# A change to a kernel

A Trainium2 kernel in Tile. Each change is traced through the code before it is run; then its result is given, and at the end why.

## The inputs

From the reference program:

~~~python
D_MODEL = 1024
BATCH = 1
SEQ = 2048
DEPTH = 1
CTX_LEN = 256
GRID_W = 64
RET_HEADS = 4
RET_DK = 128
RET_DV = 128
RET_CHUNK = 128
RET_W = RET_HEADS * RET_DV
RET_SCALE = RET_DK ** -0.5
ATT_HEADS = 8
ATT_KV_HEADS = 2
ATT_GROUP = ATT_HEADS // ATT_KV_HEADS
ATT_HD = 64
ATT_W = ATT_HEADS * ATT_HD
ATT_SCALE = ATT_HD ** -0.5
Q_BLOCK = 128
MIX_W = RET_W + ATT_W
D_FF = 4 * D_MODEL
ROPE_BASE = 10000.0
EPS = 1e-6
RQ_OFF = 0
RK_OFF = RQ_OFF + RET_HEADS * RET_DK
RV_OFF = RK_OFF + RET_HEADS * RET_DK
RG_OFF = RV_OFF + RET_W
AQ_OFF = RG_OFF + RET_W
AK_OFF = AQ_OFF + ATT_W
AV_OFF = AK_OFF + ATT_KV_HEADS * ATT_HD
D_IN = AV_OFF + ATT_KV_HEADS * ATT_HD
SPLIT_IDX = [RK_OFF, RV_OFF, RG_OFF, AQ_OFF, AK_OFF, AV_OFF]
kernel_name = "hybrid_retention_gqa_dit_layer"
_drawn_inputs = setup_inputs
def setup_inputs(seed: int = 0) -> dict:
    key = jax.random.key(seed)
    ks = jax.random.split(key, 17)
    f32 = jnp.float32
    nrm = lambda k, shape, s: jax.random.normal(k, shape, f32) * s
    base_rate = -(5.0 + jnp.arange(RET_HEADS, dtype=f32)) * np.float32(np.log(2.0))
    return {
        "x": nrm(ks[0], (BATCH, SEQ, D_MODEL), 1.0),
        "c": nrm(ks[1], (BATCH, D_MODEL), 1.0),
        "ctx": nrm(ks[2], (BATCH, CTX_LEN, D_MODEL), 1.0),
        "c_ctx": nrm(ks[3], (D_MODEL,), 1.0),
        "w_mod": nrm(ks[4], (DEPTH, D_MODEL, 6 * D_MODEL), 0.01),
        "b_mod": nrm(ks[5], (DEPTH, 6 * D_MODEL), 0.02),
        "norm1_g": 1.0 + nrm(ks[6], (DEPTH, D_MODEL), 0.02),
        "norm2_g": 1.0 + nrm(ks[7], (DEPTH, D_MODEL), 0.02),
        "w_in": nrm(ks[8], (DEPTH, D_MODEL, D_IN), D_MODEL ** -0.5),
        "w_out": nrm(ks[9], (DEPTH, MIX_W, D_MODEL), MIX_W ** -0.5),
        "ret_log_rate": base_rate[None, None, :] + nrm(ks[10], (DEPTH, 2, RET_HEADS), 0.05),
        "ret_gn_g": 1.0 + nrm(ks[11], (DEPTH, RET_W), 0.02),
        "q_norm_g": 1.0 + nrm(ks[12], (DEPTH, ATT_HD), 0.02),
        "k_norm_g": 1.0 + nrm(ks[13], (DEPTH, ATT_HD), 0.02),
        "w_ff1": nrm(ks[14], (DEPTH, D_MODEL, D_FF), D_MODEL ** -0.5),
        "w_ff2": nrm(ks[15], (DEPTH, D_FF, D_MODEL), D_FF ** -0.5),
        "final_norm_g": 1.0 + nrm(ks[16], (D_MODEL,), 0.02),
    }
def setup_inputs(seed=0):
    import zlib
    import numpy as np
    out = dict(_drawn_inputs(seed))
    spreads = {}
    factors = {'ctx': 4.538,
     'c_ctx': 7.475,
     'norm1_g': 8.0,
     'norm2_g': 8.0,
     'ret_gn_g': 8.0,
     'q_norm_g': 8.0,
     'k_norm_g': 8.0,
     'final_norm_g': 2.86}
    for name, (base, spread) in spreads.items():
        noise = np.random.default_rng([zlib.crc32(name.encode()), seed]).standard_normal(out[name].shape)
        drawn = base * np.exp(spread * noise) if base else spread * noise
        out[name] = jnp.asarray(drawn.astype(out[name].dtype))
    for name, factor in factors.items():
        out[name] = (out[name] * factor).astype(out[name].dtype)
    return out
~~~

## The kernel

This version passes the check below. Parts that the changes do not touch are left out, as marked.

~~~python
import math
from contextlib import ExitStack
import numpy as np
import concourse.bass as bass
import concourse.tile as tile
from concourse import mybir
from concourse._compat import with_exitstack
from concourse.masks import make_identity
F32 = mybir.dt.float32
F32R = mybir.dt.float32r
F16 = mybir.dt.float16
BF16 = mybir.dt.bfloat16
I32 = mybir.dt.int32
AF = mybir.ActivationFunctionType
ALU = mybir.AluOpType
AX = mybir.AxisListType
PSUM = bass.MemoryType.PSUM
DRAM = bass.MemoryType.DRAM
P = 128
D = 1024
KT = D // P
SEQ = 2048
CTX = 256
NT = SEQ // P
NC = CTX // P
NK = NT + NC
H = 4
CH = 128
HD = 64
DFF = 4096
EPS = 1e-6
RSC = 128.0 ** -0.5
PSHIFT = 8
VW = 2 * HD + 1
POOL_PAIRS = (1, 4, 7)
C_RQ, C_RK, C_RV, C_RG, C_AQ, C_AKV = 0, 512, 1024, 1536, 2048, 2560
def f32(ap):
    return ap.bitcast(F32)
def bc(ap, shape):
    return ap.to_broadcast(shape)
@with_exitstack
def layer_kernel(ctx: ExitStack, tc: tile.TileContext, a: dict, out: bass.AP):
    nc = tc.nc
    mm = nc.tensor.matmul
    const = ctx.enter_context(tc.tile_pool(name="const", bufs=1, reuse_waits="tile"))
    dram = ctx.enter_context(tc.tile_pool(name="dram", bufs=1, space=DRAM))
    ident = const.tile([P, P], F32, name="ident")
    make_identity(nc, ident)
    def split(hi, lo, src, eng=None):
        nc.scalar.activation(hi, src, AF.Copy)
        (eng or nc.vector).tensor_tensor(lo, src, f32(hi), op=ALU.subtract)
    def rsqrt(pool, src, n, scale, tag):
        v = pool.tile([P, n], F32, name=f"rv_{tag}", tag=f"rv_{tag}")
        y = pool.tile([P, n], F32, name=f"ry_{tag}", tag=f"ry_{tag}")
        z = pool.tile([P, n], F32, name=f"rz_{tag}", tag=f"rz_{tag}")
# ... lines 56 to 65 left out
    def scratch(name, n, shape):
        return [dram.tile(shape, F32, name=f"{name}{i}", tag=f"{name}{i}") for i in range(n)]
# ... lines 68 to 73 left out
    av_d = dram.tile([P, 2, NK, HD], F32, name="av", tag="av")
    ret_d = scratch("ret", NT, [P, 512])
    att_d = scratch("att", NT, [P, 512])
    vm_d = dram.tile([P], F32, name="vm", tag="vm")
    h2_d = scratch("h2", NT, [P, KT, P])
    x1_d = scratch("x1", NT, [P, D])
    mod_d = [dram.tile([2, 2048], F32, name=f"mod{r}", tag=f"mod{r}") for r in range(3)]
    a1 = const.tile([P, 2, KT], F32, name="a1")
    s1 = const.tile([P, 2, KT], F32, name="s1")
    a2 = const.tile([P, KT], F32, name="a2")
    s2 = const.tile([P, KT], F32, name="s2")
    keep = ctx.enter_context(ExitStack())
    kp = keep.enter_context(tc.tile_pool(name="kp", bufs=1, reuse_waits="tile"))
    ks = kp.tile([P, 2, NK * P], F32R, name="ks")
    wv = kp.tile([P, 2, NK, VW + 1], F16, name="wv")
    inv = kp.tile([P, 1], F32, name="inv")
    dT, tf, tb = (kp.tile([P, 4, P], F32, name=n) for n in ("dT", "tf", "tb"))
    kd = kp.tile([P, 2, 4], F32, name="kd")
    cd = kp.tile([P, 2, 4], F32, name="cd")
    with ExitStack() as st:
        xp = st.enter_context(tc.tile_pool(name="xp", bufs=4, reuse_waits="tile"))
        tp = st.enter_context(tc.tile_pool(name="tp", bufs=2, reuse_waits="tile"))
        hp = st.enter_context(tc.tile_pool(name="hp", bufs=6, reuse_waits="tile"))
        wp = st.enter_context(tc.tile_pool(name="wp", bufs=6, reuse_waits="tile"))
        sg = st.enter_context(tc.tile_pool(name="sg", bufs=3, reuse_waits="tile"))
        op = st.enter_context(tc.tile_pool(name="op", bufs=2, reuse_waits="tile"))
        sm = st.enter_context(tc.tile_pool(name="sm", bufs=3, reuse_waits="tile"))
        one = st.enter_context(tc.tile_pool(name="one", bufs=1, reuse_waits="tile"))
        psM = st.enter_context(tc.tile_pool(name="psM", bufs=1, space=PSUM, reuse_waits="tile"))
        psT = st.enter_context(tc.tile_pool(name="psT", bufs=2, space=PSUM, reuse_waits="tile"))
        psO = st.enter_context(tc.tile_pool(name="psO", bufs=5, space=PSUM, reuse_waits="tile"))
        cc = one.tile([P, KT, 2], F32, name="cc")
        nc.sync.dma_start(cc, a["cc"])
        cs = one.tile([P, KT, 2], F32, name="cs")
        nc.scalar.activation(cs, cc, AF.Silu)
        cst = one.tile([P, KT, 2, 16], F32, name="cst")
        nc.vector.tensor_copy(cst, bc(cs.unsqueeze(3), [P, KT, 2, 16]))
        n1 = one.tile([P, KT], F32, name="n1")
        n2 = one.tile([P, KT], F32, name="n2")
        nc.sync.dma_start(n1, a["n1"])
        nc.sync.dma_start(n2, a["n2"])
        def modulation(r):
            b = one.tile([P, 512], F32, name=f"mb{r}", tag="mb")
            ps = psM.tile([P, 512], F32, name=f"mps{r}", tag="mps")
# ... lines 118 to 120 left out
            for kt in range(KT):
                for j2 in range(2):
                    w = sg.tile([P, 2, 512], F32, name="wst", tag="wst", bufs=4)
# ... lines 124 to 143 left out
        def columns(rows, name):
            n = sum(r.shape[0] for r in rows)
            t = one.tile([32, P], F32, name=f"cr_{name}", tag="cr")
            at = 0
            for r in rows:
                nc.scalar.dma_start(t[at : at + r.shape[0], :], r)
                at += r.shape[0]
            ps = psM.tile([P, 512], F32, name=f"cp_{name}", tag="mps")
            nc.tensor.transpose(ps[:, :n], t[:n, :], ident[:n, :n])
            return ps
        GROUPS = [[("c", 0), ("c", 1)] + [("l", i) for i in range(4)]]
        GROUPS += [[("l", i) for i in range(4, 10)], [("l", i) for i in range(10, 16)]]
        def load_x(tiles):
            res = []
            ss = sm.tile([P, 6], F32, name="ss", tag="ss")
            for n, (kind, i) in enumerate(tiles):
                x = xp.tile([P, D], F32, name=f"x_{kind}{i}", tag="x", bufs=6)
                src = a["ctx"] if kind == "c" else a["x"]
                nc.sync.dma_start(x, src[0, i * P : (i + 1) * P, :])
                junk = tp.tile([P, D], BF16, name="junk", tag="junk", bufs=1)
# ... lines 164 to 169 left out
        def make_h(tiles, xs):
            hs = []
            for (kind, i), x in zip(tiles, xs):
                c = 1 if kind == "c" else 0
                hi = hp.tile([P, KT, P], F32R, name=f"hi_{kind}{i}", tag="hhi")
                lo = hp.tile([P, KT, P], F32R, name=f"lo_{kind}{i}", tag="hlo")
                for q in range(2):
                    k0 = q * 4
                    ps = psT.tile([P, 4, P], F32, name="psx", tag="psx")
                    for k in range(4):
                        nc.tensor.transpose(ps[:, k, :], x[:, (k0 + k) * P : (k0 + k + 1) * P], ident)
                    t = tp.tile([P, 4, P], F32, name="t", tag="t")
# ... lines 182 to 190 left out
        def load_w(col, width):
            res = []
            for k in range(0, KT, 2):
                w = sg.tile([P, 2, 512], F32, name="wst", tag="wst", bufs=4)
                src = a["w_in"][0, k * P : (k + 2) * P, col : col + width]
                nc.sync.dma_start(w[:, :, :width], src.rearrange("(k p) n -> p k n", p=P))
                hi = wp.tile([P, 2, 512], F32R, name="whi", tag="whi")
                lo = wp.tile([P, 2, 512], F32R, name="wlo", tag="wlo")
                split(hi[:, :, :width], lo[:, :, :width], w[:, :, :width])
                res.append((hi, lo))
            return res
        g2 = one.tile([P, 2, 2, HD], F32, name="g2")
        nc.scalar.dma_start(g2.rearrange("p a b c -> p (a b c)"), a["qkg"].partition_broadcast(P))
        gnb = one.tile([P, 512], F32, name="gnb")
        nc.scalar.dma_start(gnb, a["ret_gn_g"][0].partition_broadcast(P))
        def rope(dst, x, c, s, h, d, add_eng):
            hd = d // 2
            t1 = op.tile([P, 512], F32, name="t1", tag="t1")
            t2 = op.tile([P, 512], F32, name="t2", tag="t2")
# ... lines 210 to 219 left out
        def head_norm(x, ps, h, tag):
            sq = tp.tile([P, 512], F32, name="sq", tag="junk", bufs=1)
            v = sq[:, : h * HD]
            nc.scalar.activation(v, ps, AF.Square)
            ss = sm.tile([P, h], F32, name=f"hs_{tag}", tag=f"hs_{tag}")
            nc.vector.tensor_reduce(ss, v.rearrange("p (h d) -> p h d", h=h), axis=AX.X, op=ALU.add)
            return rsqrt(sm, ss, h, 1.0 / HD, tag)
        def att_tables(i):
            b = op.tile([P, 2, HD], F32, name="atb", tag="atb")
            nc.scalar.dma_start(b, a["att_cs"][i * P : (i + 1) * P])
            t = op.tile([P, 2, 2, HD], F32, name="att", tag="att")
            nc.gpsimd.tensor_tensor(t, g2, bc(b.unsqueeze(1), [P, 2, 2, HD]), op=ALU.mult)
            return t
        def ret_tables(i):
            b = op.tile([P, 2, P], F32, name="rtb", tag="rtb")
            nc.scalar.dma_start(b, a["ret_cs"][i * P : (i + 1) * P])
            return b
        later = []
        def post(col, kind, i, ps):
            row = i if kind == "c" else i + NC
            if col == C_RQ or col == C_RK:
                x = op.tile([P, 512], F32, name="xs", tag="xs")
# ... lines 242 to 246 left out
                y = op.tile([P, 512], F32, name="ys", tag="ys")
# ... lines 248 to 258 left out
                def turn(y=y, dst=qt_d[i] if col == C_RQ else kt_d[i]):
                    pt = psT.tile([P, 4, P], F32, name="psx", tag="psx")
                    for h in range(H):
                        nc.tensor.transpose(pt[:, h], y[:, h * P : (h + 1) * P], ident)
                    z = op.tile([P, 4, P], F32, name="zs", tag="xs")
                    nc.scalar.activation(z, pt, AF.Copy)
                    nc.sync.dma_start(dst.rearrange("p (h t) -> p h t", h=H), z)
                later.append(turn)
            elif col == C_RV:
                x = op.tile([P, 512], F32, name="xs", tag="xs")
                nc.scalar.activation(x, ps, AF.Copy)
                nc.sync.dma_start(rv_d[row], x)
            elif col == C_RG:
                x = op.tile([P, 512], F32, name="xs", tag="xs")
                nc.scalar.activation(x, ps, AF.Silu)
                y = op.tile([P, 512], F32, name="ys", tag="ys")
                nc.gpsimd.tensor_tensor(y, x, gnb, op=ALU.mult)
                nc.sync.dma_start(rg_d[i], y)
            elif col == C_AQ:
                x = op.tile([P, 512], F32, name="xs", tag="xs")
# ... lines 279 to 282 left out
                y = op.tile([P, 512], F32, name="ys", tag="ys")
# ... lines 284 to 286 left out
                def turn(y=y):
                    pt = psT.tile([P, 4, P], F32, name="psx", tag="psx")
                    for j in range(4):
                        nc.tensor.transpose(pt[:, j], y[:, j * P : (j + 1) * P], ident)
                    qh = op.tile([P, 4, P], F32R, name="qh", tag="t1")
                    nc.scalar.activation(qh, pt, AF.Copy)
                    ql = op.tile([P, 4, P], F32, name="ql", tag="t2")
                    nc.vector.tensor_tensor(ql, pt, f32(qh), op=ALU.subtract)
                    nc.sync.dma_start(aq_d[i][:, 0], f32(qh))
                    nc.sync.dma_start(aq_d[i][:, 1], ql)
                later.append(turn)
            else:
                x = op.tile([P, 512], F32, name="xs", tag="xs")
# ... lines 300 to 303 left out
                kn = op.tile([P, 2, 2, HD], F32, name="kn", tag="kn")
# ... lines 305 to 311 left out
                kh = op.tile([P, 2, HD], F32R, name="kh", tag="kh")
                nc.scalar.activation(kh, y3, AF.Copy)
                nc.vector.tensor_tensor(kn[:, :, 1], y3, f32(kh), op=ALU.subtract)
                def turn(kn=kn):
                    pt = psT.tile([P, 4, P], F32, name="psx", tag="psx")
                    for g in range(2):
                        nc.tensor.transpose(pt[:, g], kn[:, g].rearrange("p a b -> p (a b)"), ident)
                    nc.vector.tensor_copy(ks[:, :, row * P : (row + 1) * P], pt[:, :2])
                later.append(turn)
        def value_parts():
            x = {}
            def load():
                nc.vector.memset(wv[:, :, :, HD : HD + 1], 1.0)
                for i in range(3):
                    x[i] = xp.tile([P, 2, 6, HD], F32, name="vn", tag="x", bufs=6)
                    nc.sync.dma_start(x[i], av_d[:, :, 6 * i : 6 * i + 6])
            def greatest():
                m = sm.tile([P, 4], F32, name="vm", tag="vm", bufs=1)
                for i in range(3):
                    v = x[i].rearrange("p g k d -> p (g k d)")
                    nc.vector.tensor_reduce(
                        m[:, i : i + 1], v, axis=AX.X, op=ALU.max, apply_absolute_value=True
                    )
                nc.vector.tensor_reduce(m[:, 3:], m[:, :3], axis=AX.X, op=ALU.max)
                nc.sync.dma_start(vm_d, m[:, 3:])
                x["m"] = xp.tile([P, P], F32, name="vma", tag="x", bufs=6)
                nc.sync.dma_start(x["m"], vm_d.partition_broadcast(P))
            def scale():
                e = sm.tile([P, 1], F32, name="ve", tag="ve", bufs=1)
                nc.vector.tensor_reduce(e, x["m"], axis=AX.X, op=ALU.max)
                nc.vector.tensor_scalar_max(e, e, 1e-30)
                nc.vector.tensor_single_scalar(e.bitcast(I32), e.bitcast(I32), 0x7F800000, op=ALU.bitwise_and)
                x["s"] = sm.tile([P, 1], F32, name="vsc", tag="vsc", bufs=1)
                nc.vector.reciprocal(x["s"], e)
                nc.vector.tensor_scalar_mul(x["s"], x["s"], 8192.0)
                nc.vector.tensor_scalar_mul(inv, e, 2.0**-13)
            def parts(i):
                w, v = wv[:, :, 6 * i : 6 * i + 6], x[i]
                nc.vector.tensor_scalar_mul(v, v, x["s"])
                nc.scalar.activation(w[:, :, :, :HD], v, AF.Copy)
                nc.vector.tensor_tensor(w[:, :, :, HD + 1 : VW], v, w[:, :, :, :HD], op=ALU.subtract)
            return [load, greatest, scale] + [lambda i=i: parts(i) for i in range(3)]
        def decay_tables():
            x = {}
            def load():
                x["rel"] = xp.tile([P, 4, P], F32, name="rel", tag="x", bufs=6)
                nc.sync.dma_start(x["rel"], a["rel"])
                w = x["w"] = xp.tile([P, D], F32, name="dw", tag="x", bufs=6)
                nc.sync.dma_start(w[:, :8], a["ret_log_rate"][0].rearrange("a b -> (a b)").partition_broadcast(P))
                nc.sync.dma_start(w[:, 8:10], a["pos"])
# ... lines 362 to 382 left out
            def tables(h):
                rel, lg = x["rel"], x["lg"]
                tmp = x["w"][:, 128 * (h + 1) : 128 * (h + 2)]
                nc.vector.tensor_scalar_mul(tmp, rel[:, 0], lg[:, h : h + 1])
                nc.vector.scalar_tensor_tensor(
                    tmp, rel[:, 1], lg[:, 4 + h : 5 + h], tmp, op0=ALU.mult, op1=ALU.add
                )
                nc.scalar.activation(dT[:, h], tmp, AF.Exp)
                nc.vector.tensor_tensor(dT[:, h], dT[:, h], ident, op=ALU.add)
                nc.scalar.activation(tf[:, h], rel[:, 2], AF.Exp, scale=lg[:, h : h + 1])
                nc.scalar.activation(tb[:, h], rel[:, 3], AF.Exp, scale=lg[:, 4 + h : 5 + h])
            def rest():
                lg, pos = x["lg"], x["w"][:, 8:10]
                nc.scalar.activation(kd[:, 0], lg[:, 0:4], AF.Exp, scale=pos[:, 0:1])
                nc.scalar.activation(kd[:, 1], lg[:, 4:8], AF.Exp, scale=pos[:, 1:2])
                nc.scalar.activation(cd.rearrange("p a b -> p (a b)"), lg, AF.Exp, scale=128.0)
            return [load, rates] + [lambda h=h: tables(h) for h in range(4)] + [rest]
        CHUNKS = [(C_AKV, 256), (C_AQ, 512), (C_RK, 512), (C_RV, 512), (C_RQ, 512), (C_RG, 512)]
        PLAN = [CHUNKS] * 3
# ... lines 402 to 413 left out
        for n, (g, c) in enumerate(todo):
# ... lines 415 to 427 left out
            for m, ((kind, i), (hi, lo)) in enumerate(zip(GROUPS[g], hs)):
                if not (kind == "c" and col in (C_RQ, C_RG, C_AQ)):
                    ps = psO.tile([P, 512], F32, name="pso", tag="pso")
# ... lines 431 to 460 left out
    with ExitStack() as st:
        qp = st.enter_context(tc.tile_pool(name="qp", bufs=3, reuse_waits="tile"))
        sm = st.enter_context(tc.tile_pool(name="sm2", bufs=4, reuse_waits="tile"))
        op = st.enter_context(tc.tile_pool(name="op2", bufs=2, reuse_waits="tile"))
        vp = st.enter_context(tc.tile_pool(name="vp", bufs=1, reuse_waits="tile"))
        pp = st.enter_context(tc.tile_pool(name="pp", bufs=3, reuse_waits="tile"))
        psX = st.enter_context(tc.tile_pool(name="psX", bufs=1, space=PSUM, reuse_waits="tile"))
        psS = st.enter_context(tc.tile_pool(name="psS", bufs=2, space=PSUM, reuse_waits="tile"))
        psV = st.enter_context(tc.tile_pool(name="psV", bufs=1, space=PSUM, reuse_waits="tile"))
        ks2 = vp.tile([P, 2, NK * P], F32R, name="ks2")
        unit = vp.tile([P, 1], F32, name="unit")
        nc.vector.tensor_tensor(unit, ident[:, 64:65], ident[:, 96:97], op=ALU.add)
        shift = vp.tile([P, 1], F32, name="shift")
        nc.vector.memset(shift, PSHIFT * math.log(2.0))
        zeros = vp.tile([P, P], F16, name="zeros")
        nc.vector.memset(zeros, 0.0)
        mts = [vp.tile([P, 4, P], F32, name=f"mt{i}") for i in range(2)]
        for mt in mts:
            nc.gpsimd.memset(mt, 0.0)
        def more_keys(g, i):
            s = slice(i * 768, (i + 1) * 768)
            nc.scalar.activation(ks2[:64, g, s], f32(ks[:64, g, s]), AF.Copy)
            nc.vector.tensor_copy(ks2[64:, g, s], bc(unit[64:], [64, 768]))
        def bank(i, shape=(P, 4, P)):
            return psX.tile(list(shape), F32, name=f"bank{i}", tag=f"bank{i}")
        class Group:
            def __init__(self, t, g):
                self.t, self.g = t, g
                self.p, self.hi, self.lo, self.s = {}, {}, {}, {}
            def load(self):
                self.q = qp.tile([P, 2, 4, P], F32, name="q32", tag="q32", bufs=1)
                for e in range(2):
                    src = aq_d[self.t][64 * e : 64 * e + 64, :, 2 * self.g : 2 * self.g + 2]
                    q = self.q.rearrange("p x (j e) t -> p x j e t", e=2)
                    nc.sync.dma_start(q[:64, :, :, e], src)
                    nc.sync.dma_start(q[64:, 0, :, e], src[:, 0])
            def convert(self):
                self.qr = qp.tile([P, 2, 4, P], F32R, name="qr", tag="qr")
                nc.scalar.activation(self.qr[:, 0], self.q[:, 0], AF.Copy)
                nc.scalar.activation(self.qr[:64, 1], self.q[:64, 1], AF.Copy)
                self.nm = sm.tile([P, 2, 2, 5], F32, name="nm", tag="nm")
            def piece(self, i):
                self.m = psS.tile([P, 512], F32, name="mp", tag="mp")
                h, r = i // 9 * 2, i % 9
                if r < 8:
                    k = ks[:, self.g, r % 4 * 512 : (r % 4 + 1) * 512]
                    mm(self.m, self.qr[:, 0, h + r // 4], k, start=True, stop=True)
                else:
                    for e in range(2):
                        k = ks[:, self.g, 2048:]
                        mm(self.m[:, 256 * e : 256 * e + 256], self.qr[:, 0, h + e], k, start=True, stop=True)
                self.pieces = getattr(self, "pieces", {})
                self.pieces[i] = self.m
            def maximum(self, i):
                h, r = i // 9, i % 9
                m = self.pieces.pop(i)
                if r < 8:
                    src, dst = m, self.nm[:, h, r // 4, r % 4 : r % 4 + 1]
                else:
                    src, dst = m.rearrange("p (e k) -> p e k", e=2), self.nm[:, h, :, 4]
                nc.vector.tensor_reduce(dst, src, axis=AX.X, op=ALU.max, negate=True)
            def least(self, mt):
                self.mt = mt
                nm = self.nm.rearrange("p a b c -> p (a b) c")
                for c in (64, 96):
                    nc.vector.tensor_reduce(mt[:, :, c], nm, axis=AX.X, op=ALU.min)
            def turn(self):
                self.m = psS.tile([P, 512], F32, name="mp", tag="mp")
                for h in range(4):
                    nc.tensor.transpose(self.m[:, h * P : (h + 1) * P], self.mt[:, h], ident)
            def rows(self):
                m = self.m.rearrange("p (h t) -> p h t", h=4)
                nc.scalar.activation(self.qr[64:, 1], m[64:], AF.Copy)
            def rows2(self):
                m = self.m.rearrange("p (h t) -> p h t", h=4)
                nc.vector.tensor_tensor(self.qr[96:, 1], m[96:], f32(self.qr[96:, 1]), op=ALU.subtract)
            def scores(self, kt):
                ps = self.s[kt] = psS.tile([P, 512], F32, name="st", tag="st")
                k = slice(kt * P, (kt + 1) * P)
                q = self.qr.rearrange("p x h t -> p x (h t)")
                mm(ps, ks[:, self.g, k], q[:, 0], start=True, stop=False)
                mm(ps, ks2[:, self.g, k], q[:, 1], start=False, stop=True)
            def exp(self, kt):
                if kt % 2 == 0:
                    self.p[kt // 2] = pp.tile([P, 2, 512], F32, name="p32", tag="p32")
                nc.scalar.activation(self.p[kt // 2][:, kt % 2], self.s.pop(kt), AF.Exp, bias=shift)
            def cast(self, j):
                hi = self.hi[j] = pp.tile([P, 2, 512], F16, name="phi", tag="phi")
                nc.scalar.activation(hi, self.p[j], AF.Copy)
            def low(self, j):
                lo = self.lo[j] = pp.tile([P, 2, 512], F16, name="plo", tag="plo")
                eng = nc.gpsimd if j in POOL_PAIRS else nc.vector
                eng.tensor_tensor(lo, self.p.pop(j), self.hi[j], op=ALU.subtract)
            def values(self, j):
                if j == 0:
                    self.o = [psV.tile([P, 2, VW], F32, name=f"o{b}", tag=f"o{b}") for b in range(2)]
# ... lines 557 to 559 left out
                for i in range(2):
                    v = wv[:, self.g, 2 * j + i]
                    for h in range(4):
                        o = self.o[h // 2][:, h % 2]
                        c = slice(h * P, (h + 1) * P)
                        last = 2 * j + i == NK - 1 and h % 2 == 1
                        mm(o[:, : HD + 1], lo[:, i, c], v[:, : HD + 1], start=False, stop=False)
                        mm(o, hi[:, i, c], v[:, :VW], start=False, stop=last)
            def evacuate(self):
                self.so = op.tile([P, 4, VW], F32, name="so", tag="so")
                nc.scalar.activation(self.so[:, :2], self.o[0], AF.Copy)
                nc.scalar.activation(self.so[:, 2:], self.o[1], AF.Copy)
            def invert(self):
                self.r = sm.tile([P, 4], F32, name="r", tag="r")
                nc.vector.reciprocal(self.r, self.so[:, :, HD])
                nc.vector.tensor_scalar_mul(self.r, self.r, inv)
            def combine(self):
                at = self.at = op.tile([P, 4, HD], F32, name="at", tag="at")
                nc.gpsimd.tensor_tensor(at, self.so[:, :, :HD], self.so[:, :, HD + 1 :], op=ALU.add)
                nc.gpsimd.tensor_tensor(at, at, bc(self.r.unsqueeze(2), [P, 4, HD]), op=ALU.mult)
            def store(self):
                dst = att_d[self.t][:, 4 * HD * self.g : 4 * HD * (self.g + 1)]
                nc.sync.dma_start(dst, self.at.rearrange("p h d -> p (h d)"))
        order = [(t, g) for t in range(NT - 1, -1, -1) for g in range(2)]
        events = {}
        def on(k, phase, fn, *args):
            events.setdefault((k, phase), []).append((fn, args))
        def run(k, phase):
            for fn, args in events.pop((k, phase), ()):
                fn(*args)
        chain = []
        def link():
            if chain:
                chain.pop(0)()
        def rsqrt_chain(src, n, scale, tag):
            v, y, z = (sm.tile([P, n], F32, name=f"c{x}_{tag}", tag=f"c{x}_{tag}") for x in "vyz")
# ... lines 596 to 601 left out
            for _ in range(3):
                chain.append(lambda: nc.vector.tensor_mul(z, y, y))
                chain.append(lambda: stt(z, z, -0.5, v, op0=ALU.mult, op1=ALU.mult))
                chain.append(lambda: stt(y, z, 1.5, y, op0=ALU.add, op1=ALU.mult))
            return y
        LAG = 21
        def attention():
            gs = [Group(*o) for o in order]
            for n, g in enumerate(gs):
                k = NK * n
                on(k - 14, "dma", g.load)
                on(k - 5, "late", g.convert)
                for i in range(NK):
                    on(k + i, "piece", g.piece, i)
                    on(k + i + 1, "maximum", g.maximum, i)
                on(k + NK, "chain", g.least, mts[n % 2])
                on(k + NK + 1, "piece", g.turn)
                on(k + NK + 2, "cast", g.rows)
                on(k + NK + 2, "low", g.rows2)
                k += LAG
                for i in range(NK):
                    on(k + i, "scores", g.scores, i)
                    on(k + i + 1, "exp", g.exp, i)
                for j in range(NK // 2):
                    on(k + 2 * j + 3, "cast", g.cast, j)
                    on(k + 2 * j + 4, "low", g.low, j)
                    on(k + 2 * j + 6, "values", g.values, j)
                k += NK + 5
                on(k, "cast", g.evacuate)
                on(k + 1, "chain", g.invert)
                on(k + 2, "late", g.combine)
                on(k + 3, "dma", g.store)
            return NK * len(gs) + LAG + 8
        RF = 9
        pools = {}
        def ret_load(src, tag, bufs=1):
            t = pools["ret"].tile([P, 4, P], F32, name=tag, tag=tag, bufs=bufs)
            nc.sync.dma_start(t.rearrange("p h d -> p (h d)"), src)
            return t
        def retention(k0):
            x = {}
            def take(c, *what):
                for w in what:
                    src = {"qt": qt_d, "kt": kt_d, "gate": rg_d, "rk": rk_d, "rv": rv_d}[w][c]
                    x[w, c] = ret_load(src, "o" + w, {"rk": 3, "rv": 3, "gate": 1}.get(w, 2))
            def new(w, c, bufs=1):
                x[w, c] = pools["ret"].tile([P, 4, P], F32, name=w, tag="o" + w, bufs=bufs)
                return x[w, c]
            def weigh(d, c):
                k = bc(kd[:, d].unsqueeze(2), [P, 4, P])
                nc.gpsimd.tensor_tensor(new("kw", c, 2), x["rk", c], k, op=ALU.mult)
            def product(c, b, hs):
                if 0 in hs:
                    x["ps", c] = bank(b)
                for h in hs:
                    mm(x["ps", c][:, h], x["kw", c][:, h], x["rv", c][:, h], start=True, stop=True)
            def update(d, c, old, to, tag):
                t = x[to] = pools["ret"].tile([P, 4, P], F32, name="state", tag=tag, bufs=2 if tag == "sb" else 1)
                ps = x.pop(("ps", c))
                if old is None:
                    nc.scalar.activation(t, ps, AF.Copy)
                    return
                for h in range(4):
                    nc.vector.scalar_tensor_tensor(
                        t[:, h], x[old][:, h], cd[:, d, h : h + 1], ps[:, h], op0=ALU.mult, op1=ALU.add
                    )
            def decay(c, w, table):
                nc.gpsimd.tensor_tensor(new(w, c, 2), x["qt", c], table, op=ALU.mult)
            def score(c, hs):
                if 0 in hs:
                    x["ps", c] = bank(0)
                for h in hs:
                    mm(x["ps", c][:, h], x["kt", c][:, h], x["qt", c][:, h], start=True, stop=True)
            def mask(c):
                nc.vector.tensor_tensor(new("at", c), x.pop(("ps", c)), dT, op=ALU.mult)
            def head(c, h):
                if h == 0:
                    x["po", c] = bank(1)
                ps = x["po", c]
                mm(ps[:, h], x["qf", c][:, h], x["f", c][:, h], start=True, stop=False)
                mm(ps[:, h], x["qb", c][:, h], x["b", c][:, h], start=False, stop=False)
                mm(ps[:, h], x["at", c][:, h], x["rv", c + NC][:, h], start=False, stop=True)
            def ocopy(c):
                nc.scalar.activation(new("o", c, 2), x.pop(("po", c)), AF.Copy)
            def stats(c, hs):
                if 0 in hs:
                    x["st", c] = sm.tile([P, 4, 6], F32, name="bn", tag="bn")
                    x["mv", c] = sm.tile([P, 4, 2], F32, name="mv", tag="mv")
                for h in hs:
                    nc.vector.bn_stats(x["st", c][:, h], x["o", c][:, h])
                for h in hs:
                    nc.vector.bn_aggr(x["mv", c][:, h], x["st", c][:, h])
            def root(c):
                mv = x["mv", c]
                r = x["r", c] = rsqrt_chain(mv[:, :, 1], 4, 1.0, "gn")
                mr = x["mr", c] = sm.tile([P, 4], F32, name="mr", tag="mr")
                chain.append(
                    lambda: nc.vector.scalar_tensor_tensor(mr, mv[:, :, 0], -1.0, r, op0=ALU.mult, op1=ALU.mult)
                )
            def norm(c):
                o, r, mr = x["o", c], x["r", c], x["mr", c]
                for h in range(4):
                    nc.gpsimd.tensor_scalar(
                        o[:, h], o[:, h], r[:, h : h + 1], mr[:, h : h + 1], op0=ALU.mult, op1=ALU.add
                    )
            def gated(c):
                o = x["o", c]
                nc.gpsimd.tensor_tensor(o, o, x["gate", c], op=ALU.mult)
            def store(c):
                nc.sync.dma_start(ret_d[c], x["o", c].rearrange("p h d -> p (h d)"))
            SF = 2
            todo = [(0, c) for c in range(NK - 1)] + [(1, 1), (1, 0)]
            for n, (d, c) in enumerate(todo):
                k = k0 + SF * n
                on(k - 5, "dma", take, c, "rk", "rv")
                on(k - 2, "late", weigh, d, c)
                on(k, "pe", product, c, n % 2, (0, 1))
                on(k + 1, "pe", product, c, n % 2, (2, 3))
                if d == 0:
                    old, to, tag = None if c == 0 else ("f", c - 2), ("f", c - 1), f"sf{c}"
                else:
                    old, to, tag = None if c == 1 else ("b", NT), ("b", NT - 1 + c), "sb"
                on(k + 2, "early", update, d, c, old, to, tag)
            k0 += SF * len(todo) + 2
            for n in range(NT):
                c, k = NT - 1 - n, k0 + RF * n
                on(k - 9, "dma", take, c, "qt", "kt")
                on(k - 3, "late", decay, c, "qf", tf)
                on(k - 6, "dma", take, c + NC, "rk", "rv")
                on(k - 2, "late", decay, c, "qb", tb)
                on(k, "pe", score, c, (0, 1))
                on(k + 1, "pe", score, c, (2, 3))
                on(k + 2, "late", mask, c)
                for h in range(4):
                    on(k + 5 + h, "pe", head, c, h)
                if c > 0:
                    on(k - 1, "late", weigh, 1, c + NC)
                    on(k + 3, "pe", product, c + NC, 0, (0, 1))
                    on(k + 4, "pe", product, c + NC, 0, (2, 3))
                    on(k + 5, "late", update, 1, c + NC, ("b", c), ("b", c - 1), "sb")
                on(k + 9, "late", ocopy, c)
                on(k + 10, "dma", take, c, "gate")
                on(k + 10, "late", stats, c, (0, 1))
                on(k + 11, "late", stats, c, (2, 3))
                on(k + 11, "late", root, c)
                on(k + 17, "late", norm, c)
                on(k + 18, "late", gated, c)
                on(k + 18, "dma", store, c)
            return k0 + RF * NT + 11
        OF = 24
        PLACES = (0, 1, 2, 4, 5, 6, 8, 9, 11, 12, 13, 15, 16, 17, 19, 20)
        def output_weights(k0):
            w_ = {}
            def start():
                wo = pools["wo"]
                pools["whi"] = wo.tile([P, KT, D], F32R, name="wohi")
                pools["wlo"] = wo.tile([P, KT, D], F32R, name="wolo")
                for n in range(2):
                    w_["g1", n] = wo.tile([P, 512], F32, name="g1b", tag="u", bufs=2)
                    nc.sync.dma_start(w_["g1", n], mod_d[1][0, n * 512 : (n + 1) * 512].partition_broadcast(P))
            def fetch(k, n):
                w_[k, n] = pools["wo"].tile([P, 512], F32, name="wos", tag="wos", bufs=7)
                nc.sync.dma_start(w_[k, n], a["w_out"][0, k * P : (k + 1) * P, n * 512 : (n + 1) * 512])
            def gate(k, n):
                nc.gpsimd.tensor_tensor(w_[k, n], w_[k, n], w_["g1", n], op=ALU.mult)
            def part(k, n, i):
                c = slice(n * 512, (n + 1) * 512)
                hi, lo = pools["whi"][:, k, c], pools["wlo"][:, k, c]
                if i == 0:
                    nc.scalar.activation(hi, w_[k, n], AF.Copy)
                else:
                    nc.vector.tensor_tensor(lo, w_[k, n], f32(hi), op=ALU.subtract)
            on(k0, "begin", start)
            for i in range(2 * KT):
                k, piece = k0 + i, (i % KT, i // KT)
                on(k, "dma", fetch, *piece)
                on(k + 4, "late", gate, *piece)
                on(k + 5, "late", part, *piece, 0)
                on(k + 6, "late", part, *piece, 1)
            return k0 + 14
        def output_tile(t, k):
            y = {}
            def fetch(w, src):
                y[w] = pools["wo"].tile([P, 512], F32, name="m" + w, tag="m" + w)
                nc.sync.dma_start(y[w], src[t])
            def fetch_x():
                y["x"] = pools["wo"].tile([P, D], F32, name="xr", tag="xr", bufs=2)
                nc.sync.dma_start(y["x"], a["x"][0, t * P : (t + 1) * P, :])
            def transpose(w):
                y["ps"] = bank(1)
                for q in range(4):
                    nc.tensor.transpose(y["ps"][:, q], y[w][:, q * P : (q + 1) * P], ident)
            def part(w, i):
                if i == 0:
                    y[w, 0] = pools["wo"].tile([P, 4, P], F32R, name=f"{w}hi", tag=f"{w}hi")
                    y[w, 1] = pools["wo"].tile([P, 4, P], F32R, name=f"{w}lo", tag=f"{w}lo")
                    nc.scalar.activation(y[w, 0], y["ps"], AF.Copy)
                else:
                    nc.vector.tensor_tensor(y[w, 1], y["ps"], f32(y[w, 0]), op=ALU.subtract)
            def product(n, k):
                c = slice(n * 512, (n + 1) * 512)
                if k == 0:
                    y["acc"] = bank(0, (P, 512))
                w = "ra"[k // 4]
                hi, lo = y[w, 0][:, k % 4], y[w, 1][:, k % 4]
                wh, wl = pools["whi"][:, k, c], pools["wlo"][:, k, c]
                mm(y["acc"], hi, wh, start=k == 0, stop=False)
                mm(y["acc"], hi, wl, start=False, stop=False)
                mm(y["acc"], lo, wh, start=False, stop=k == KT - 1)
            def add(n):
                c = slice(n * 512, (n + 1) * 512)
                nc.vector.tensor_tensor(y["x"][:, c], y["acc"], y["x"][:, c], op=ALU.add)
            def squares():
                y["ss"] = sm.tile([P, 2], F32, name="ss", tag="ss")
                for n in range(2):
                    junk = pools["wo"].tile([P, 512], F32, name="junk", tag="u", bufs=2)
                    nc.scalar.activation(
                        junk, y["x"][:, n * 512 : (n + 1) * 512], AF.Square, accum_out=y["ss"][:, n : n + 1]
                    )
            def store_x():
                nc.sync.dma_start(x1_d[t], y["x"])
            def root():
                ss = y["ss"]
                chain.append(lambda: nc.vector.tensor_tensor(ss[:, :1], ss[:, :1], ss[:, 1:], op=ALU.add))
                y["r"] = rsqrt_chain(ss[:, :1], 1, 1.0 / D, "f")
            def norm():
                nc.gpsimd.tensor_scalar(y["x"], y["x"], y["r"], 1.0, op0=ALU.mult, op1=ALU.mult)
            def transpose_x(q):
                y["ps"] = bank(1)
                for i in range(4):
                    nc.tensor.transpose(y["ps"][:, i], y["x"][:, (4 * q + i) * P : (4 * q + i + 1) * P], ident)
            def modulate(q):
                s = slice(4 * q, 4 * q + 4)
                u = y["u", q] = pools["wo"].tile([P, 4, P], F32, name="u", tag="u", bufs=2)
                nc.vector.tensor_tensor(u, y["ps"], bc(a2[:, s].unsqueeze(2), [P, 4, P]), op=ALU.mult)
            def shift_(q):
                s = slice(4 * q, 4 * q + 4)
                u = y["u", q]
                nc.gpsimd.tensor_tensor(u, u, bc(s2[:, s].unsqueeze(2), [P, 4, P]), op=ALU.add)
            def store_h(q):
                nc.sync.dma_start(h2_d[t][:, 4 * q : 4 * q + 4], y["u", q])
            on(k - 14, "dma", fetch, "r", ret_d)
            on(k - 9, "pe", transpose, "r")
            on(k - 8, "cast", part, "r", 0)
            on(k - 8, "late", part, "r", 1)
            on(k - 11, "dma", fetch, "a", att_d)
            on(k - 5, "pe", transpose, "a")
            on(k - 3, "cast", part, "a", 0)
            on(k - 3, "late", part, "a", 1)
            on(k, "dma", fetch_x)
            for j, at in enumerate(PLACES):
                on(k + at, "pe", product, j // 8, j % 8)
            on(k + 10, "early", add, 0)
            on(k + 21, "early", add, 1)
            on(k + 21, "late", squares)
            on(k + 22, "dma", store_x)
            on(k + 22, "late", root)
            on(k + 26, "late", norm)
            for q in range(2):
                on(k + 27 + 4 * q, "pe", transpose_x, q)
                on(k + 28 + 4 * q, "early", modulate, q)
                on(k + 28 + 4 * q, "late", shift_, q)
                on(k + 29 + 4 * q, "dma", store_h, q)
            return k + 34
        side = ExitStack()
        pools["ret"] = side.enter_context(tc.tile_pool(name="rp", bufs=1, reuse_waits="tile"))
        for g in range(2):
            for i in range(3):
                on(2 + 9 * g + 3 * i, "late", more_keys, g, i)
        last = attention()
        end = retention(6)
        def swap():
            side.close()
            pools["wo"] = side.enter_context(tc.tile_pool(name="wo", bufs=1, reuse_waits="tile"))
        on(end, "begin", swap)
        k = output_weights(end)
        for n, t in enumerate(range(NT - 1, -1, -1)):
            k = max(k, 2 * NK * n + 79)
            last = max(last, output_tile(t, k))
            k += OF
        PHASES = ("begin", "scores", "piece", "maximum", "early", "exp", "cast", "low", "chain", "pe", "values")
        PHASES += ("late", "dma")
        with tc.manual_schedule():
            for k in range(min(events)[0], last + 1):
                for phase in PHASES:
                    run(k, phase)
                    if phase in ("maximum", "early", "low", "late"):
                        link()
        assert not events and not chain
        side.close()
    keep.close()
    with ExitStack() as st:
        sg = st.enter_context(tc.tile_pool(name="fs", bufs=3))
        wp = st.enter_context(tc.tile_pool(name="fw", bufs=6))
        w2p = st.enter_context(tc.tile_pool(name="fw2", bufs=3))
        rp = st.enter_context(tc.tile_pool(name="fr", bufs=2))
        hp = st.enter_context(tc.tile_pool(name="fh", bufs=1))
        up = st.enter_context(tc.tile_pool(name="fu", bufs=6))
        ap_ = st.enter_context(tc.tile_pool(name="fa", bufs=8))
        xp = st.enter_context(tc.tile_pool(name="fx", bufs=2))
        sm = st.enter_context(tc.tile_pool(name="fsm", bufs=2))
        one = st.enter_context(tc.tile_pool(name="f1", bufs=1))
        ps1 = st.enter_context(tc.tile_pool(name="fp1", bufs=4, space=PSUM))
        ps2 = st.enter_context(tc.tile_pool(name="fp2", bufs=4, space=PSUM))
        g2b = one.tile([P, D], F32, name="g2b")
        nc.sync.dma_start(g2b, mod_d[2][0, 1024:2048].partition_broadcast(P))
        fgb = one.tile([P, D], F32, name="fgb")
        nc.sync.dma_start(fgb, a["final_norm_g"].partition_broadcast(P))
        FB = 256
        NB = DFF // FB
        def weights(b):
            r1, r2 = [], []
            for k in range(0, KT, 2):
                w = sg.tile([P, 2, FB], F32, name="w1s", tag="ws")
                src = a["w_ff1"][0, k * P : (k + 2) * P, b * FB : (b + 1) * FB]
                nc.sync.dma_start(w, src.rearrange("(k p) n -> p k n", p=P))
                hi = wp.tile([P, 2, FB], F32R, name="w1hi", tag="w1hi")
                lo = wp.tile([P, 2, FB], F32R, name="w1lo", tag="w1lo")
                split(hi, lo, w)
                r1.append((hi, lo))
            for f in range(FB // P):
                hi = w2p.tile([P, D], F32R, name="w2hi", tag="w2hi")
                lo = w2p.tile([P, D], F32R, name="w2lo", tag="w2lo")
                for n in range(2):
                    c = slice(n * 512, (n + 1) * 512)
                    w = sg.tile([P, 512], F32, name="w2s", tag="ws")
# ... lines 928 to 930 left out
                r2.append((hi, lo))
            return r1, r2
        def make_h2(order):
            res = []
            for tg in range(2):
                hi = hp.tile([P, KT, 512], F32R, name="h2hi", tag=f"h2hi{tg}")
                lo = hp.tile([P, KT, 512], F32R, name="h2lo", tag=f"h2lo{tg}")
                res.append((hi, lo))
                for j in range(4):
                    for q in range(2):
                        u = rp.tile([P, 4, P], F32, name="u", tag="u", bufs=4)
                        nc.sync.dma_start(u, h2_d[order[tg * 4 + j]][:, 4 * q : 4 * q + 4])
                        s = (slice(4 * q, 4 * q + 4), slice(j * P, (j + 1) * P))
                        split(hi[:, s[0], s[1]], lo[:, s[0], s[1]], u)
            return res
        def up_proj(h2, w1):
            us = {}
            for f in range(FB // P):
                for tg in range(2):
                    ps = ps1.tile([P, 512], F32, name="pu", tag="pu")
# ... lines 951 to 956 left out
                    r = rp.tile([P, 512], F32, name="r", tag="r")
                    nc.scalar.activation(r, ps, AF.Relu)
                    uh = up.tile([P, 512], F32R, name="uh", tag="uh")
                    ul = up.tile([P, 512], F32R, name="ul", tag="ul")
                    q = rp.tile([P, 512], F32, name="q", tag="q")
                    nc.gpsimd.tensor_tensor(q, r, r, op=ALU.mult)
                    split(uh, ul, q)
                    us[f, tg] = (uh, ul)
            return us
        def finish(t, acc):
            x = xp.tile([P, D], F32, name="junk", tag="junk")
            ss = sm.tile([P, 1], F32, name="ss", tag="ss")
            nc.scalar.activation(x, acc, AF.Square, accum_out=ss)
            r = rsqrt(sm, ss, 1, 1.0 / D, "f")
            nc.vector.scalar_tensor_tensor(acc, acc, r, fgb, op0=ALU.mult, op1=ALU.mult)
            nc.sync.dma_start(out[0, t * P : (t + 1) * P, :], acc)
# ... lines 973 to 975 left out
        for hf, order in enumerate(halves):
            accs = []
            for t in order:
                accs.append(ap_.tile([P, D], F32, name="acc", tag="acc"))
                nc.sync.dma_start(accs[-1], x1_d[t])
            for b in range(NB):
# ... lines 982 to 987 left out
                for m, t in enumerate(order):
                    for n in range(2):
                        c = slice(n * 512, (n + 1) * 512)
                        ps = ps2.tile([P, 512], F32, name="pd", tag="pd")
# ... lines 992 to 1000 left out
def _constants():
    f = np.float32
    t = np.arange(SEQ, dtype=f)
    def freqs(n):
        return (np.float32(10000.0) ** (-np.arange(n, dtype=f) / f(n))).astype(f)
# ... lines 1006 to 1009 left out
    col = np.tile(np.arange(64, dtype=f), SEQ // 64)
# ... lines 1011 to 1019 left out
def kernel(**inputs):
# ... lines 1021 to 1023 left out
    def cols(v):
        return np.ascontiguousarray(v.reshape(KT, P).T)
# ... lines 1026 to 1039 left out
    aps = {
        k: nc.dram_tensor(f"in_{k}", v.shape, mybir.dt.from_np(v.dtype), kind="ExternalInput").ap()
        for k, v in arrays.items()
    }
    out = nc.dram_tensor("out_0", (1, SEQ, D), F32, kind="ExternalOutput").ap()
# ... lines 1045 to 1049 left out
~~~

## The check

Each version is built for the chip and then run in the instruction-level simulator with its race detector on. The run must end, and the outputs must be finite and agree with the reference within bounds. A version can fail by a data race, a semaphore race, a deadlock, NaN or inf, wrong values, a read of memory that it has not written, or a refusal by the build. The simulator fills memory that was never written with NaN and refuses most reads of bytes that still belong to an earlier tile. Tile gives a tile its slot at its first write; tiles of one tag take their slots in the order in which the code first writes them, while other ready work may be reordered; a deadlock over slots is found when the kernel is built.

## Change 1, to the kernel above

~~~diff
--- before.py
+++ after.py
@@ -604,7 +604,7 @@
                 chain.append(lambda: stt(z, z, -0.5, v, op0=ALU.mult, op1=ALU.mult))
                 chain.append(lambda: stt(y, z, 1.5, y, op0=ALU.add, op1=ALU.mult))
             return y
-        LAG = 21
+        LAG = 22
         def attention():
             gs = [Group(*o) for o in order]
             for n, g in enumerate(gs):
@@ -617,7 +617,7 @@
                 on(k + NK, "chain", g.least, mts[n % 2])
                 on(k + NK + 1, "piece", g.turn)
                 on(k + NK + 2, "cast", g.rows)
-                on(k + NK + 2, "low", g.rows2)
+                on(k + NK + 3, "early", g.rows2)
                 k += LAG
                 for i in range(NK):
                     on(k + i, "scores", g.scores, i)
@@ -740,14 +740,14 @@
                     on(k + 4, "pe", product, c + NC, 0, (2, 3))
                     on(k + 5, "late", update, 1, c + NC, ("b", c), ("b", c - 1), "sb")
                 on(k + 9, "late", ocopy, c)
-                on(k + 10, "dma", take, c, "gate")
+                on(k + 12, "dma", take, c, "gate")
                 on(k + 10, "late", stats, c, (0, 1))
                 on(k + 11, "late", stats, c, (2, 3))
                 on(k + 11, "late", root, c)
-                on(k + 17, "late", norm, c)
-                on(k + 18, "late", gated, c)
-                on(k + 18, "dma", store, c)
-            return k0 + RF * NT + 11
+                on(k + 19, "late", norm, c)
+                on(k + 20, "late", gated, c)
+                on(k + 20, "dma", store, c)
+            return k0 + RF * NT + 13
         OF = 24
         PLACES = (0, 1, 2, 4, 5, 6, 8, 9, 11, 12, 13, 15, 16, 17, 19, 20)
         def output_weights(k0):
@@ -843,11 +843,11 @@
             on(k - 14, "dma", fetch, "r", ret_d)
             on(k - 9, "pe", transpose, "r")
             on(k - 8, "cast", part, "r", 0)
-            on(k - 8, "late", part, "r", 1)
+            on(k - 7, "early", part, "r", 1)
             on(k - 11, "dma", fetch, "a", att_d)
             on(k - 5, "pe", transpose, "a")
             on(k - 3, "cast", part, "a", 0)
-            on(k - 3, "late", part, "a", 1)
+            on(k - 2, "early", part, "a", 1)
             on(k, "dma", fetch_x)
             for j, at in enumerate(PLACES):
                 on(k + at, "pe", product, j // 8, j % 8)
@@ -876,9 +876,10 @@
         on(end, "begin", swap)
         k = output_weights(end)
         for n, t in enumerate(range(NT - 1, -1, -1)):
-            k = max(k, 2 * NK * n + 79)
+            k0, k = k, max(k + OF * (n > 0), 2 * NK * n + 80)
+            while n and k - k0 in (29, 30, 31, 33, 34, 35, 38, 39):
+                k += 1
             last = max(last, output_tile(t, k))
-            k += OF
         PHASES = ("begin", "scores", "piece", "maximum", "early", "exp", "cast", "low", "chain", "pe", "values")
         PHASES += ("late", "dma")
         with tc.manual_schedule():
~~~

### Trace

1. The hunks in order:
 - `LAG` goes from 21 to 22, which moves every scores, exp, cast, low, values, evacuate and store event one step later.
 - `rows2` moves from step k+20 "low" to k+21 "early". It touches PSUM tag "mp" and `qr[96:,1]`.
 - In retention, "gate" is taken at k+12, `norm` runs at k+19, `gated` and `store` at k+20, and the return grows by 2. Tags "ogate" (one buffer) and "oo" (two).
 - In the output tile, `part(w, 1)` moves to k-7 and k-2 "early". It touches bank1 and tags "rlo" and "alo".
 - The placement loop gets a new spacing rule and 80 in place of 79.

2. LAG and `qr`. Does a score read rows that are not ready? Group 0 has k=0: `convert` at -5, pieces at 0..17, `least` at 18, `turn` at 19 "piece", `rows` at 20 "cast", `rows2` at 21 "early". The first score is at 22 "scores", so all of `qr[:,1]` is written in program order before that read. With LAG 21 the score would have preceded "early" of step 21, so the two edits belong together. The last score of the group is at 39. Tag "qr" has three slots, and group 3 converts at 54-5=49. `more_keys` ends at step 2+9+6=17, before 22. `nm` has four slots and `mts` is reused 36 steps later. These close.

3. The relations inside the shifted part (exp, cast, low, values, evacuate, invert, combine, store) all hang on the same k, so "st", "p32", "phi", "plo", "o0" and "o1" keep their spacing of 18 steps per group. Which earlier buffer now meets a later one? Only `qr`, settled above, and `att_d`, taken in step 8.

4. Tag "mp" has two slots, and the transposed tile now lives longer. Is there a cycle? Take group 0's turn beside group 1 (start 18):
 - Step 18: piece 0' while piece 17 is read by its maximum, also in step 18.
 - Step 19: `turn` takes piece 17's slot, call it A. Then piece 1' waits for max 0' and takes B.
 - Step 20: piece 2' comes next. A is held until `rows2` at 21 "early"; B is held until max 1' at 20 "maximum".
 - Step 21: piece 3', then max 2' in "maximum", then `rows2` in "early".
 On VectorE max 2' precedes `rows2`. If piece 2' were tied to A, piece 2' would wait for `rows2`, `rows2` would sit behind max 2', and max 2' would wait for piece 2': a cycle.

5. Is piece 2' tied to A? Slots come from a free pool, given at the first write, rather than by strict rotation. The first release is B, by max 1', which needs only piece 1', already issued. So piece 2' takes B. Piece 3' then waits for max 2' and takes B again, and `rows2` frees A for piece 4'. `rows` on ScalarE needs only `turn`. VectorE work between max 1' and `rows2` reads PE results issued before or after piece 2', and piece 2' no longer depends on `rows2`. Under free-pool allocation the cycle does not form; only a strict rotation would make it. This closes on the allocator's stated behaviour and remains the riskiest place.

6. Retention gate. "ogate" has one buffer. It is taken at k+12 "dma", read by `gated` at k+20 "late", and taken next at k+9+12=k+21 "dma". The reader is issued before the next load. Left at k+10, the next take would have been at k+19, ahead of `gated`; the shift to 12 avoids that. "oo" has two buffers: allocated at k+9, stored at k+20, slot reused at k+27. `norm` reads `r` and `mr`, built by `chain` from k+11 with four links a step. The chain's length is partly left out, but norm moves from +17 to +19, which gives it more time than before. The links that share the queue are the group ones (`least`, `invert` run directly in "chain", not queued) and this root.

7. End of retention: `k0` = 6+2·19+2 = 46, the last chunk starts at 46+135 = 181, its store is at 201, and the returned end is 46+144+13 = 203. `swap` closes the pool at 203 "begin", after step 201. Closed.

8. Output placement. `output_weights(203)` returns 217.
 - n=0: 217. Steps of 24 follow while 36n+80 is smaller, up to n=11 at 481.
 - n=12: max(505, 512)=512, distance 31, listed, so 513 (distance 32).
 - n=13: 548 has distance 35, so 549 (36).
 - n=14: 584 to 585 (36). n=15: 621 (36... max(609, 620)=620, distance 35, moved to 621).
 `att_d[t]` is stored by group 2n+1 at 18(2n+1)+22+23+3 = 36n+66, and fetched no earlier than 36n+80-11 = 36n+69. `ret_d` is fetched from 203 on, after the last store at 201.

9. Bank1 with the longer hold. Holds for a tile at k: r from k-9 "pe" to k-7 "early"; a from k-5 "pe" to k-2 "early"; x from k+27 to k+28 "early" and from k+31 to k+32 "early". Does a transposition start inside another's hold whose reader lies behind it on VectorE?
 - Distance 24: the next r is k+15..17, a is k+19..22; both clear of 27.
 - Distance 32: r is 23..25. a starts at 27 "pe", after x0, whose transposes are registered first; it waits for modulate at 28 and is released at 30, before 31.
 - Distance 36: r starts at 27 behind x0 and is freed at 29; a starts at 31 behind x1 and is freed at 34.
 In the equal-start cases PE waits only for `modulate` one step on, and the maximum ahead of it reads a piece issued before the wait. A distance of 31 would have put a at 26..29 around x0 at 27, and the loop skips it. Closed.

10. "rlo" and "alo" have one buffer each. The last read of r is PLACES[11]=15, the next r parts are at k+16 and k+17. The last a read is at 20, the next a parts at 21 and 22. First reads: r at k after k-7, a at k+4 after k-2. Bank0: first add at k+10 "early" precedes the product at k+11; second add at 21 precedes 24. "xr" has two buffers, used to k+31 and reused at k+48 or later.

11. Engine rules: no operand changes, only times. VectorE and ScalarE may read PSUM, and as the Trainium skill's PSUM page asks, accesses to one bank must be ordered; the Tile dependencies of each tile give that for bank1 and "mp".

12. Weighing: every buffer relation closes, and the arithmetic of the distances matches the holds. The riskiest access is piece 2' against the held "mp" tile, closed by max 1' releasing the other slot first. A residual chance of a build deadlock stays there. The forecast is a pass.

Verdict before the run: it passes the check (chance of passing: 75 in 100).

### Result

The version passed the check.

## Why change 1 passed

A near version deadlocked:

~~~text
DeadlockException: Deadlock detected!
Tile bank1_18964 (needed by I-18965, InstMatmult from kernel.py::832) is waiting for a slot of tag 'bank1' (without tag= or offset=, a tile's tag is its name) of pool 'psX' (bufs=1); all of that tag's slots are held by bank1_18918.
If the tiles on a line above must be live at the same time, raise bufs= for their tag or give some of them another tag.
  line 1045, in kernel: with tile.TileContext(nc, schedule_with_timeline_sim=True) as tc:
~~~

From that version to this one:

~~~diff
--- before.py
+++ after.py
@@ -877,7 +877,8 @@
         k = output_weights(end)
         for n, t in enumerate(range(NT - 1, -1, -1)):
-            k = max(k, 2 * NK * n + 79)
+            k0, k = k, max(k + OF * (n > 0), 2 * NK * n + 80)
+            while n and k - k0 in (29, 30, 31, 33, 34, 35, 38, 39):
+                k += 1
             last = max(last, output_tile(t, k))
-            k += OF
         PHASES = ("begin", "scores", "piece", "maximum", "early", "exp", "cast", "low", "chain", "pe", "values")
         PHASES += ("late", "dma")
~~~

The place most easily broken is the single `bank1` slot, shared by `transpose("r")`, `transpose("a")` and `transpose_x`. The near version placed tiles at `max(k, 2 * NK * n + 79)` and then added `OF`. Counted by hand, n=11 sits at 481 and n=12 at max(505, 511)=511, a distance of 30.

With distance 30, relative to the older tile's k, the newer tile's `transpose("a")` runs at k+25 and its `part("a", 1)` at k+28 "early". The older tile's `transpose_x(0)` runs at k+27 "pe" and its `modulate(0)` at k+28 "early". The older tile is registered first, so `modulate` stands ahead of `part` on VectorE. It needs `transpose_x`, which needs the slot that only `part` frees: a cycle.

The message says `bank1_18964` waits while `bank1_18918` holds the only slot. It also names line 832, which, counted back from the hunk that starts at line 843, is the `nc.tensor.transpose` of `transpose_x`. It does not give the values of n; by the distances the waiting tile is that of n=11 and the holder is the "a" tile of n=12.

The line `while n and k - k0 in (29, 30, 31, 33, 34, 35, 38, 39):` keeps distances to 24, 32 and 36. At 32, `transpose_x(0)` and `transpose("a")` share k+27 with the older tile first, and `modulate` frees the bank at k+28 before `part` at k+30. The deciding rule, one slot released only after its readers in the scheduled order, comes from the code and the message.

On a chip. No chip run of this version is shown, and a pass in the simulator leaves that open.

The trace in hindsight. The forecast was right. Step 9 decided it: holds of `bank1` were listed and distances 24, 32 and 36 tested, and all recount correctly. Step 8's placements also recount: 217, 481, 513, 549, 585, 621. Two details are false, without effect on the verdict. Step 10 puts the first read of a at k+4; a is first read by the product with j=4, at `PLACES[4]`, which is k+5. Step 6 counts group links in the `chain` queue; in the printed code only the two `root` functions fill it, and the group's `least` and `invert` run directly in the "chain" phase. Step 9 illustrated the fault with distance 31; the near version's distance is 30, the same cycle. It left the registration order of `modulate` before `part` unstated. Step 12 ranked the "mp" slots above `bank1` as the risk, though the near run failed on `bank1`; the pass settles that "mp" builds. Step 6's timing of the root chain rests partly on left-out lines, and step 5 rests on the allocator using a free pool.

To carry over. When a hand schedule overlaps two tiles through a one-slot tag, compute every distance between consecutive tiles. Check that the reader freeing the slot is not queued behind an instruction that needs the next holder, same-step registration order included.
